# A change to a kernel

A Trainium2 kernel in raw Bass for eight cores. Each change is traced through the code before it is run; then its result is given, and at the end why.

## The inputs

From the reference program:

~~~python
D_MODEL = 2048
BATCH = 2
SEQ = 4096
DEPTH = 4
PLE_DIM = 256
ATTN_WIDTH = D_MODEL // 2
POOL_WIDTH = D_MODEL - ATTN_WIDTH
HEAD_DIM = 64
N_HEADS = ATTN_WIDTH // HEAD_DIM
N_KV_HEADS = max(1, N_HEADS // 8)
KV_GROUP = N_HEADS // N_KV_HEADS
WINDOW = 128
BLOCK = WINDOW
POOL_WINDOWS = (2, 4, 8, 16)
N_POOL_GROUPS = len(POOL_WINDOWS)
POOL_GROUP_DIM = POOL_WIDTH // N_POOL_GROUPS
REL_BUCKETS = 32
REL_MAX_DIST = 128
LN_EPS = 1e-5
DEEPNORM_ALPHA = (2.0 * DEPTH) ** 0.25
DEEPNORM_BETA = (8.0 * DEPTH) ** -0.25
Q_COLS = N_HEADS * HEAD_DIM
KV_COLS = N_KV_HEADS * HEAD_DIM
SPLIT_SIZES = (Q_COLS, KV_COLS, KV_COLS, ATTN_WIDTH, POOL_WIDTH, POOL_WIDTH)
SPLIT_POINTS = tuple(int(c) for c in np.cumsum(SPLIT_SIZES)[:-1])
IN_COLS = int(sum(SPLIT_SIZES))
def setup_inputs(seed: int = 0) -> dict:
    key = jax.random.key(seed)
    ks = jax.random.split(key, 14)
    f32 = jnp.float32
    x = jax.random.normal(ks[0], (BATCH, SEQ, D_MODEL), f32)
    p = jax.random.normal(ks[1], (DEPTH, BATCH, SEQ, PLE_DIM), f32)
    w_in = jax.random.normal(ks[2], (DEPTH, D_MODEL, IN_COLS), f32) * D_MODEL ** -0.5
    b_in = jax.random.normal(ks[3], (DEPTH, IN_COLS), f32) * 0.02
    w_out = jax.random.normal(ks[4], (DEPTH, D_MODEL, D_MODEL), f32) * (D_MODEL ** -0.5 * DEEPNORM_BETA)
    attn_sinks = jax.random.normal(ks[5], (DEPTH, N_HEADS), f32) * 0.5
    rel_bias = jax.random.normal(ks[6], (REL_BUCKETS, N_HEADS), f32) * 0.1
    w_pool = jax.random.normal(ks[7], (DEPTH, N_POOL_GROUPS, POOL_GROUP_DIM, POOL_GROUP_DIM), f32) * POOL_GROUP_DIM ** -0.5
    pool_scale = 1.0 + 0.1 * jax.random.normal(ks[8], (DEPTH, POOL_WIDTH), f32)
    w_ple = jax.random.normal(ks[9], (DEPTH, PLE_DIM, D_MODEL), f32) * PLE_DIM ** -0.5
    w_gate_ple = jax.random.normal(ks[10], (DEPTH, D_MODEL, D_MODEL), f32) * D_MODEL ** -0.5
    ln_gain = 1.0 + 0.02 * jax.random.normal(ks[11], (DEPTH, D_MODEL), f32)
    ln_bias = 0.02 * jax.random.normal(ks[12], (DEPTH, D_MODEL), f32)
    return {"x": x, "p": p, "w_in": w_in, "b_in": b_in, "w_out": w_out,
            "attn_sinks": attn_sinks, "rel_bias": rel_bias, "w_pool": w_pool,
            "pool_scale": pool_scale, "w_ple": w_ple, "w_gate_ple": w_gate_ple,
            "ln_gain": ln_gain, "ln_bias": ln_bias}
~~~

## The kernel

This version passes the check below. Parts that the changes do not touch are left out, as marked.

~~~python
import math
from contextlib import ExitStack
import numpy as np
import concourse.bass as bass
import concourse.mybir as mybir
from concourse.bass_utils import run_bass_kernel_spmd
F32 = mybir.dt.float32
BF16 = mybir.dt.bfloat16
U8 = mybir.dt.uint8
I32 = mybir.dt.int32
AF = mybir.ActivationFunctionType
ALU = mybir.AluOpType
AX = mybir.AxisListType
ESZ = {F32: 4, BF16: 2, U8: 1, I32: 4}
D = 2048
DC = 16
DEPTH = 4
B, S = 2, 4096
NCORES = 8
CHUNK = 1024
HALO = 512
T = CHUNK + HALO
NBLK = T // 128
KEEP = (NBLK - 1) * 128
ALPHA = (2.0 * DEPTH) ** 0.25
LN_EPS = 1e-5
SPLIT = 7
POOL_WINDOWS = (2, 4, 8, 16)
BIG = 1e30
NA = 34
CHUNK_AT = {"k": 0, "v": 1, "q": 2, "ga": 10, "u": 18, "gp": 26}
C_Q, C_K, C_GA, C_U, C_GP, C_PS, C_GAIN, C_BIAS, NCOL = 0, 8, 9, 17, 25, 33, 41, 57, 73
NSLOT = 5
ARENA_BYTES = 211456
class Arena:
    def __init__(self, tensor, size):
        self.t = tensor
        self.size = size
        self.top = 0
    def alloc(self, nbytes):
        off = (self.top + 31) // 32 * 32
        self.top = off + nbytes
        assert self.top <= self.size, ("SBUF arena overflow", self.top, self.size)
        return off
    def view(self, off, shape, dtype):
        n = int(np.prod(shape)) * ESZ[dtype]
        v = self.t[:, off:off + n].bitcast(dtype)
        if len(shape) == 1:
            return v
        names = "abcde"[:len(shape)]
        pat = "p (" + " ".join(names) + ") -> p " + " ".join(names)
        kw = {names[i]: shape[i] for i in range(len(shape) - 1)}
        return v.rearrange(pat, **kw)
    def new(self, shape, dtype):
        n = int(np.prod(shape)) * ESZ[dtype]
        off = self.alloc(n)
        return self.view(off, shape, dtype)
class Signal:
    def __init__(self, nc, stack, name, keys):
        self.sem = stack.enter_context(nc.semaphore(name))
        self.at = {k: i + 1 for i, k in enumerate(keys)}
        self.n = 0
    def __getitem__(self, key):
        return self.sem, self.at[key]
    def up(self, key):
        self.n += 1
        assert self.at[key] == self.n, key
        return self.sem, 1
class Landing:
    def __init__(self, nc, stack, name):
        self.sem = stack.enter_context(nc.semaphore(name))
        self.n = 0
    def up(self):
        self.n += 1
        return self.sem, 16
    def nth(self, n):
        return self.sem, 16 * n
ADD_AT = 3
NROOT = 15
class Slot:
    def __init__(self, kind, idx):
        self.kind, self.idx = kind, idx
        self.map = []
        self.square, self.add, self.part, self.root = [], [], [], []
        self.score, self.turn, self.value = [], [], []
class Pass:
    def __init__(self, l, half):
        self.l, self.half = l, half
        self.b0, self.b1 = (l + 1, SPLIT) if half == "A" else (SPLIT, NBLK)
        self.nb = self.b1 - self.b0
        self.cross = self.nb == 5 and l > 0
        self.ringed = not self.cross and self.nb > 4
        self.deep = 3 if self.cross else 2
        self.N = 128 * self.nb
        self.hal = 128 if half == "A" else 0
        self.wide = self.hal + self.N
        self.x0 = 128 * (self.b0 - 1)
        self.key0 = 0 if half == "A" else 1
        self.edge = 128 * (4 - self.b0) if half == "A" else None
        self.subs = [(j, i) for j in range(8) for i in range(self.nb)]
        seq = [("k", 0), ("v", 0), ("q", 0)]
        for j in range(4):
            a = "u" if j % 2 == 0 else "gp"
            ab = (j, j + 1) if j % 2 == 0 else (j - 1, j)
            seq += [(a, ab[0]), ("ga", j), ("g", 2 * j), (a, ab[1]), ("q", j + 1), ("g", 2 * j + 1)]
        seq += [("u", 4), ("ga", 4), ("g", 8), ("q", 5), ("u", 5), ("g", 9), ("ga", 5), ("gp", 4), ("q", 6), ("g", 10), ("gp", 5),
                ("ga", 6), ("g", 11), ("q", 7), ("u", 6), ("g", 12), ("ga", 7), ("u", 7), ("g", 13), ("gp", 6), ("g", 14),
                ("gp", 7), ("g", 15)]
        self.slots = [Slot(*k) for k in seq]
        last = len(seq) - 1
        at_slot = {(s.kind, s.idx): n for n, s in enumerate(self.slots)}
        for jb, with_chunk in enumerate([("ga", 1), ("q", 2), ("ga", 3), ("q", 4), ("q", 6), ("ga", 6)]):
            self.slots[at_slot[with_chunk]].map.append(jb)
        self.slots[-1].map = [6, 7]
        for d in range(16):
            self.slots[2 + d].square.append(d)
            self.slots[ADD_AT + d].add.append(d)
        for k in range(3):
            at = (19, 24, 30)[k]
            self.slots[at].part.append(k)
            for i in range(4):
                self.slots[at + i].root += [(k, 4 * i + m) for m in range(4) if 4 * i + m < NROOT]
        self.late = []
        at = 2
        for n, (j, i) in enumerate(self.subs):
            if self.nb > 5:
                at = n + 3 - (n > 10) - (n > 33)
            else:
                at = max(at + 1, at_slot["q", j] + 1, 3 + n * 42 // (len(self.subs) - 1))
            assert at > at_slot["q", j] and at + 3 > at_slot["ga", j]
            self.slots[at].score.append(n)
            self.slots[min(at + 2, last)].turn.append(n)
            to = at + (4 if self.cross else 3)
            (self.slots[to].value if to <= last else self.late).append(n)
def pool_steps(p):
    return [2 + 2 * (pg + 2) + (2 if p.half == "A" else 0) - (0 if p.half == "A" else 1) for pg in range(4)]
def splits(n):
    return [(a, min(a + 512, n)) for a in range(0, n, 512)]
def build_program(n_layers):
    L = n_layers
    assert L == DEPTH
    nc = bass.Bass("TRN2", target_bir_lowering=False)
    def dram(name, shape, kind="ExternalInput"):
        return nc.dram_tensor(name, list(shape), F32, kind=kind).ap()
    xT_d = dram("xT", [DC, 128, T])
    pT_d = dram("pT", [L, 128, 2, T])
    wA_d = dram("wA", [L, NA, 128, 2048])
    wP_d = dram("wP", [L, 4, 128, 512])
    wG_d = dram("wG", [L, DC, 128, 2048])
    wO_d = dram("wO", [L, DC, 128, 2048])
    wE_d = dram("wE", [L, DC, 128, 256])
    cols_d = dram("cols", [128, L * NCOL])
    sink_d = dram("sink", [128, L * 16])
    vbias_d = dram("vbias", [128, L * 128])
    bias_d = dram("bias", [128, 16 * 256])
    mask_d = dram("mask", [128, 256])
    flag_d = dram("flag", [128, 8])
    invc_d = dram("invc", [128, 64])
    ident_d = dram("ident", [128, 128])
    out_d = dram("outT", [DC, 128, CHUNK], kind="ExternalOutput")
    stack = ExitStack()
    arena_t = stack.enter_context(nc.sbuf_tensor("arena", [128, ARENA_BYTES], U8))
    psum_t = stack.enter_context(nc.psum_tensor("psum", [128, 8, 512], F32))
    A = Arena(arena_t, ARENA_BYTES)
    x_off = A.alloc(DC * KEEP * 4)
    X = A.view(x_off, [DC, KEEP], F32)
    rxh = A.alloc(24576)
    rab = A.alloc(24576)
    ET = A.new([16, 256], BF16)
    KT = A.new([2, 7 * 128], BF16)
    VT = A.new([7, 2, 128], BF16)
    WS = A.new([NSLOT, 2048], BF16)
    Q_off = A.alloc(2 * 1280)
    SC = A.new([2, 2, 257], F32)
    PR = A.new([2, 2, 256], BF16)
    PTT = A.new([2, 2, 256], BF16)
    gt_off = A.alloc(4 * 2560)
    u_off = A.alloc(2624)
    t_off = A.alloc(2 * 1344)
    pt_off = A.alloc(2560)
    WE = A.new([2, 256], BF16)
    WP = A.new([512], BF16)
    COLS = A.new([L, NCOL], F32)
    HALF = A.new([L, 24], F32)
    SINK = A.new([L, 8, 2], F32)
    VB = A.new([2, 128], F32)
    FLAG = A.new([8], F32)
    NEGF = A.new([1], F32)
    INVC = A.new([4, 16], F32)
    IDF = A.new([128], F32)
    IDENT = A.new([128], BF16)
    ONEF = A.new([128], F32)
    ONE = A.new([2], BF16)
    NEGM = A.new([2, 2], F32)
    SUM = A.new([2, 2], F32)
    REC = A.new([2, 2], F32)
    UC = A.new([8, 16], F32)
    ST = A.new([16], F32)
    VAR, TMP, RS, MR = (A.new([8], F32) for _ in range(4))
    def ring(s):
        return psum_t[:, 2 * s:2 * s + 2, :].rearrange("p a b -> p (a b)")
    score_bank = psum_t[:, 4, :]
    spare_banks = [psum_t[:, 5 - k:7 - k, :].rearrange("p a b -> p (a b)") for k in range(2)]
    turn_bank = psum_t[:, 6, 0:256].bitcast(BF16).rearrange("p (a b) -> p a b", a=2)
    stat_bank = psum_t[:, 6, :]
    sums_bank = psum_t[:, 5, :].rearrange("p (a b) -> p a b", a=2)
    value_bank = psum_t[:, 7, :]
    passes = [Pass(l, h) for l in range(L) for h in "AB"]
    first, final = passes[0], passes[-1]
    no = {p: i for i, p in enumerate(passes)}
    def prev(p):
        return passes[no[p] - 1] if no[p] else None
    def xh(p, dc, a, b):
        if p is first:
            return A.view(x_off, [DC, KEEP * 2], BF16)[:, dc, KEEP * 2 - p.wide + a:KEEP * 2 - p.wide + b]
        return A.view(rxh, [DC, p.wide], BF16)[:, dc, a:b]
    def ab(p, j):
        return A.view(rab, [DC, p.N], BF16)[:, j, :]
    def big_tile(p, k):
        if p is first:
            return A.view(gt_off + k * 3072 if k < 3 else rxh, [768], F32)
        return A.view(gt_off + k * 2560, [p.N], F32)
    def gate_a(p, j):
        return big_tile(p, j % 2)
    def th_tile(p):
        return big_tile(p, 2)
    def gate_p(p, jb):
        return big_tile(p, 3 if jb < 7 else 0)
    def q_tile(p, j):
        if p is first:
            return A.view(rxh + 3072 + (j % 2) * 1536, [768], BF16)
        return A.view(Q_off + (j % 2) * 1280, [p.N], BF16)
    def u_tile(p):
        return A.view(rxh + 6144 if p is first else u_off, [16 + p.N], F32)
    def t_tile(p, k):
        if p is first:
            return A.view(rxh + 9312 + k * 1600, [400], F32)
        return A.view(t_off + k * 1344, [336], F32)
    def p_tile(p):
        return A.view(rxh + 12544 if p is first else pt_off, [2, p.N], BF16)
    def y_tile(k, dch):
        return A.view(gt_off + k * 2560, [2, final.N], BF16)[:, dch % 2, :]
    def diag_tile(k):
        return A.view(gt_off + 5120 + k * 2560, [final.N], F32)
    def sums(q, k):
        if q is first:
            return A.view((rxh, rab)[k] + 20480, [6, 128], F32)
        if q is final:
            return A.view((gt_off + 5120, rab + 20480)[k], [q.nb, 128], F32)
        return X[:, 5 * k:5 * k + q.nb, 0:128]
    def squares(q, d):
        if q is first:
            return [(0, 4, A.view(rxh + 23552, [4, 128], BF16)), (4, 6, A.view(rab + 23552, [2, 128], BF16))]
        at = 128 * (d % 2)
        return [(0, q.nb, A.view(x_off, [DC, KEEP * 2], BF16)[:, 10:10 + q.nb, at:at + 128])]
    def root_tile(q, k, n):
        if q is first:
            return A.view((rxh, rab)[k] + 23552, [2, 128], F32)[:, 0:n, :]
        return X[:, 10 + 2 * k:10 + 2 * k + n, 0:128]
    def blocks(v):
        return v.rearrange("p (a b) -> p a b", b=128)
    def stat_parts(q):
        return [(a, min(a + 2, q.nb)) for a in range(0, q.nb, 2)]
    def diff_tile(p, j):
        return ab(p, 8 + (j + 2 if j < 6 else j))
    def edge_table(p):
        return A.view(rxh + 20480 if p is first else rab + 23552, [2, 256], BF16)
    def xrow(p, d):
        return X[:, d, p.x0:p.x0 + p.N]
    chunks, through = [], []
    for p in passes:
        for s in p.slots:
            chunks.append((p, s.kind, s.idx))
            through.append((p, s.kind, s.idx))
            if s.kind == "g" and p.ringed:
                through.append((p, "e", s.idx))
            through += [(p, "map", jb) for jb in s.map if jb == 6 or p.ringed and jb < 7]
        for d in range(DC):
            chunks.append((p, "o", d))
# ... lines 280 to 283 left out
    def bank(key):
        return ring(through_no[key] % 2) if key in through_no else spare_banks[1 if key[0].ringed else 0]
    def sig(name, keys):
        return Signal(nc, stack, name, list(keys))
# ... lines 288 to 293 left out
    sub_no = {k: i for i, k in enumerate(of_subs)}
    crossed = [(p, n) for p, n in of_subs if p.cross]
    straight = [(p, n) for p, n in of_subs if not p.cross]
    two_heads = [(p, n, hd) for p, n in of_subs for hd in range(2)]
    edges = [(p, n) for p, n in of_subs if p.half == "A" and p.b0 + p.subs[n][1] == 4]
    def normed_at(d):
        return [0, 1] if d == 0 else [d + 1] if d < DC - 1 else []
    def copied_at(q, d):
        if q is first and d in (13, 14):
            return [13, 14] if d == 14 else []
        return normed_at(d - 1) if d else []
    chunk_mm = sig("chunk_mm", chunks)
    ple_mm = sig("ple_mm", rows)
    map_mm = sig("map_mm", [(p, jb) for p in passes for jb in range(8)])
# ... lines 308 to 336 left out
    prob_out = sig("prob_out", two_heads)
# ... lines 338 to 356 left out
    NCONST = 6
    def last_sub(p):
        return p, len(p.subs) - 1
    def turned(key):
        if not key[0].cross:
            return turn_out[key]
        k = key[1] % 3
        return turn_in[k].nth(1 + [x for x in crossed if x[1] % 3 == k].index(key))
    def prob_tile(p, n):
        k = n % p.deep
        return PR[:, k] if k < 2 else A.view(rab + 21504, [2, 256], BF16)
    def turned_tile(p, n):
        k = n % p.deep
        return PTT[:, k] if k < 2 else A.view(rab + 20480, [2, 256], BF16)
    def values_through(p, n):
        if n >= p.deep:
            return value_mm[p, n - p.deep]
        return value_mm[last_sub(prev(p))] if prev(p) is not None else None
    def spare_users(p):
        order = []
        for s in p.slots:
            order += [("e", s.idx)] if s.kind == "g" and not p.ringed else []
            order += [("map", jb) for jb in s.map if jb == 7 or jb < 6 and not p.ringed]
            order += [("sum", k) for k in s.part if prev(p) is not None and k < len(stat_parts(prev(p)))]
        return order
    def sub_before(p, n, k=1):
        i = sub_no[p, n] - k
        return of_subs[i] if i >= 0 else None
    def pe_program(pe):
        def free_bank(key):
# ... lines 387 to 390 left out
            if kind == "k":
                pe.wait_ge(*k_out[p, 1])
            elif kind == "v":
                pe.wait_ge(*v_out[p])
            elif kind == "q":
                pe.wait_ge(*q_out[p, idx])
            elif kind == "u":
                pe.wait_ge(*u_out[p, idx])
            elif kind in ("ga", "gp"):
                pe.wait_ge(*gate_in[p, kind, idx])
            elif kind == "g":
                pe.wait_ge(*th_out[p, kind, idx])
            elif kind == "e":
                pe.wait_ge(*ple_sum[p, idx])
            elif kind == "map":
                pe.wait_ge(*b_out[p, idx])
            elif kind == "o":
                pe.wait_ge(*y_out[p, idx])
            else:
                pe.wait_ge(*spread_out[kind])
        def weights(key):
            n = chunk_no[key]
            pe.wait_ge(*w_in[n % NSLOT].nth(n // NSLOT + 1))
            return WS[:, n % NSLOT, :].rearrange("p (a b) -> p a b", a=DC)
        def wide_chunk(p, key, a, b):
            free_bank(key)
            W = weights(key)
            out = bank(key)
            if key[1] == "k" and no[p] >= 2:
                pe.wait_ge(*xh_out[p, DC - 1])
            for dc in range(DC):
                if key[1] == "k" and no[p] < 2 and dc % 2 == 0:
                    pe.wait_ge(*xh_in[p, dc // 2].nth(1))
                for c, d in splits(b - a):
                    mm = pe.matmul(out[:, c:d], lhsT=W[:, dc, :], rhs=xh(p, dc, a + c, a + d), start=(dc == 0), stop=(dc == DC - 1))
            mm.then_inc(*chunk_mm.up(key))
        def v_chunk(p):
            key = (p, "v", 0)
            free_bank(key)
            W = weights(key)
            out = bank(key)
            for i in range(p.wide // 128):
                for dc in range(DC):
                    mm = pe.matmul(out[:, i * 128:(i + 1) * 128], lhsT=xh(p, dc, i * 128, (i + 1) * 128), rhs=W[:, dc, :],
                                   start=(dc == 0), stop=(dc == DC - 1))
            mm.then_inc(*chunk_mm.up(key))
        def out_chunk(p, d):
            key = (p, "o", d)
            free_bank(key)
            W = weights(key)
            out = bank(key)
            order = [8, 9, 10, 11, 12, 13, 0, 1, 2, 3, 4, 5, 6, 14, 15, 7]
            for k, c in enumerate(order):
                if d == 0:
# ... lines 445 to 448 left out
                    if c == 0:
                        pe.wait_ge(*a_out[p, 7 * p.nb - 1])
                    if c == 7:
                        for n in p.late:
                            values(p, n)
                        pe.wait_ge(*a_out[last_sub(p)])
                for a, b in splits(p.N):
                    mm = pe.matmul(out[:, a:b], lhsT=W[:, c, :], rhs=ab(p, c)[:, a:b], start=(k == 0), stop=(k == DC - 1))
            mm.then_inc(*chunk_mm.up(key))
        def free_spare(p, user):
            users = spare_users(p)
            n = users.index(user)
            kind, k = users[n - 1]
            if n == 0:
                if no[p]:
                    pe.wait_ge(*b_out[prev(p), 7])
                    if not prev(p).cross:
                        pe.wait_ge(*turn_out[last_sub(prev(p))])
            elif kind == "e":
                pe.wait_ge(*ple_sum[p, k])
            elif kind == "map":
                pe.wait_ge(*b_out[p, k])
            else:
                pe.wait_ge(*root_step[prev(p), k, 1])
        def ple(p, d):
# ... lines 474 to 482 left out
            W = WE[:, n % 2, :].rearrange("p (a b) -> p a b", a=2)
# ... lines 484 to 487 left out
        def pool_map(p, jb):
            pg = jb // 2
            W = WP.rearrange("p (a b) -> p a b", a=2)
# ... lines 491 to 504 left out
        def scores(p, n):
# ... lines 506 to 511 left out
            if sub_before(p, n) is not None:
                pe.wait_ge(*score_in[sub_before(p, n) + (1,)])
            if n == 0 and no[p]:
                pe.wait_ge(*b_out[prev(p), 7])
            pe.matmul(score_bank, lhsT=q_tile(p, j)[:, i * 128:(i + 1) * 128], rhs=KT[:, :, i * 128:(i + 2) * 128], start=True,
                      stop=True).then_inc(*score_mm.up((p, n)))
        def turns(p, n):
            P = prob_tile(p, n)
            pe.wait_ge(*prob_out[p, n, 1])
            if n:
                pe.wait_ge(*turn_out[p, n - 1])
            elif prev(p) is not None:
                pe.wait_ge(*b_out[prev(p), 7])
            for hd in range(2):
                for kc in range(2):
                    cols = slice(kc * 128, (kc + 1) * 128)
                    mm = pe.transpose(out=turn_bank[:, hd, cols], in_=P[:, hd, cols], identity=IDENT)
            mm.then_inc(*turn_mm.up((p, n)))
        def values(p, n):
            j, i = p.subs[n]
            PT = turned_tile(p, n)
# ... lines 533 to 539 left out
            for kc in range(2):
                for hd in range(2):
                    mm = pe.matmul(value_bank[:, 0:128], lhsT=VT[:, i + kc, hd, :], rhs=PT[:, hd, kc * 128:(kc + 1) * 128],
                                   start=(kc == 0 and hd == 0), stop=(kc == 1 and hd == 1))
            mm.then_inc(*value_mm.up((p, n)))
        def stats(d):
            pe.wait_ge(*y_sq[d])
            if d == 0:
                pe.wait_ge(*b_out[final, 7])
            for k in range(2):
                for i in range(final.nb):
                    mm = pe.matmul(stat_bank[:, k * final.nb + i:k * final.nb + i + 1], lhsT=y_tile(k, d)[:, i * 128:(i + 1) * 128],
                                   rhs=ONE[:, 0:1], start=(d == 0 and k == 0 and i == 0), stop=(d == DC - 1), skip_group_check=True)
            mm.then_inc(*stat_mm.up(d))
        def spread(k):
            key = (final, ("r", "mr")[k], 0)
            free_bank(key)
            pe.wait_ge(*stat_step[14 + k])
            for a, b in splits(final.N):
                mm = pe.matmul(bank(key)[:, a:b], lhsT=ONEF, rhs=diag_tile(k)[:, a:b], start=True, stop=True)
            mm.then_inc(*spread_mm.up(key[1]))
        def sum_up(q, k):
            a, b = stat_parts(q)[k]
            if k == 0:
                pe.wait_ge(*row_sum[q, DC - 1, 1])
            free_spare(passes[no[q] + 1], ("sum", k))
            for i in range(2):
                mm = pe.matmul(sums_bank[:, i, 0:128 * (b - a)], lhsT=ONEF, rhs=sums(q, i)[:, a:b, :], start=True, stop=True)
            mm.then_inc(*sums_mm.up((q, k)))
        pe.wait_ge(*init["ident"])
        for p in passes:
            q = prev(p)
            for s in p.slots:
                if s.kind == "v":
                    v_chunk(p)
                elif s.kind == "k":
                    wide_chunk(p, (p, "k", 0), 0, p.wide)
                elif s.kind == "u":
                    wide_chunk(p, (p, "u", s.idx), max(p.hal - 16, 0), p.wide)
                else:
# ... lines 580 to 582 left out
                if s.kind == "g":
                    ple(p, s.idx)
                if not p.cross:
                    for n in s.turn:
                        turns(p, n)
# ... lines 588 to 591 left out
                for k in s.part:
                    if q is not None and k < len(stat_parts(q)):
                        sum_up(q, k)
            for d in range(DC):
                out_chunk(p, d)
                if p is final and d:
                    stats(d - 1)
        stats(DC - 1)
        spread(0)
        spread(1)
    def act_program(act):
        def col(p, k):
            return COLS[:, p.l, k:k + 1]
        def gate(p, kind, idx):
            key = (p, kind, idx)
            n = th_no[key]
            tile = gate_a(p, idx) if kind == "ga" else gate_p(p, idx)
            act.wait_ge(*chunk_mm[key])
            if kind == "ga" and idx > 1:
                act.wait_ge(*a_out[p, (idx - 1) * p.nb - 1])
            if kind == "gp" and 0 < idx < 7:
                act.wait_ge(*b_out[p, idx - 1])
            if kind == "gp" and idx == 7:
                act.wait_ge(*a_out[p, 7 * p.nb - 1])
            act.activation(out=tile, in_=bank(key)[:, 0:p.N], func=AF.Identity,
                           bias=col(p, (C_GA if kind == "ga" else C_GP) + idx)).then_inc(*gate_in.up(key))
# ... lines 618 to 621 left out
        def tanh(p, d):
            key = (p, "g", d)
            act.wait_ge(*chunk_mm[key])
            act.wait_ge(*th_done[th_users[th_no[key] - 1]])
            act.activation(out=th_tile(p), in_=bank(key)[:, 0:p.N], func=AF.Tanh, scale=0.5).then_inc(*th_out.up(key))
        def spread(k):
            name = ("r", "mr")[k]
            act.wait_ge(*spread_mm[name])
            act.activation(out=sums(final, 1 - k), in_=blocks(bank((final, name, 0))[:, 0:final.N]), func=AF.Copy).then_inc(*spread_out.up(name))
        def square(q, d):
            bufs = 1 if q is first else 2
            act.wait_ge(*y_out[q, d])
            if d >= bufs:
                act.wait_ge(*row_sum[q, d - bufs, 1])
            for a, b, place in squares(q, d):
                done = act.activation(out=place, in_=blocks(xrow(q, d))[:, a:b, :], func=AF.Square)
            done.then_inc(*row_sq.up((q, d)))
        def ln_final(q, d):
            act.wait_ge(*ln_sub[q, d])
            act.activation(out=xrow(q, d), in_=xrow(q, d), func=AF.Identity, bias=col(q, C_BIAS + d),
                           scale=col(q, C_GAIN + d)).then_inc(*ln_out.up((q, d)))
        act.wait_ge(*const_in.nth(NCONST))
        act.wait_ge(*init["half2"])
        for p in passes:
            q = prev(p)
            for s in p.slots:
                key = (p, s.kind, s.idx)
                if s.kind == "k":
                    act.wait_ge(*chunk_mm[key])
                    if p.half == "B":
                        act.wait_ge(*carry[q, "k"])
                    elif q is not None:
                        act.wait_ge(*score_mm[last_sub(q)])
                    elif no[p] == 0:
                        act.wait_ge(*init["zero"])
                    for hd in range(2):
                        half = slice(64 * hd, 64 * hd + 64)
                        act.activation(out=KT[half, hd, p.key0 * 128:p.key0 * 128 + p.wide], in_=bank(key)[half, 0:p.wide], func=AF.Identity,
                                       bias=COLS[half, p.l, C_K:C_K + 1]).then_inc(*k_out.up((p, hd)))
                elif s.kind == "q":
                    act.wait_ge(*chunk_mm[key])
                    if s.idx > 1:
                        act.wait_ge(*score_mm[p, (s.idx - 1) * p.nb - 1])
                    act.activation(out=q_tile(p, s.idx), in_=bank(key)[:, 0:p.N], func=AF.Identity,
                                   bias=col(p, C_Q + s.idx)).then_inc(*q_out.up((p, s.idx)))
                elif s.kind == "u":
                    act.wait_ge(*chunk_mm[key])
                    if s.idx:
                        act.wait_ge(*pool_step[p, s.idx - 1, pool_steps(p)[(s.idx - 1) // 2] - 1])
                    h = 0 if p.half == "A" else 16
                    act.activation(out=u_tile(p)[:, h:], in_=bank(key)[:, 0:16 - h + p.N], func=AF.Identity,
                                   bias=col(p, C_U + s.idx)).then_inc(*u_out.up((p, s.idx)))
                elif s.kind == "g":
                    tanh(p, s.idx)
                elif s.kind in ("ga", "gp"):
                    gate(p, s.kind, s.idx)
                for n in s.turn if not p.cross else []:
                    act.wait_ge(*turn_mm[p, n])
                    if values_through(p, n) is not None:
# ... lines 681 to 705 left out
    def dve_program(dve):
        def gate(p, kind, idx):
            key = (p, kind, idx)
            tile = gate_a(p, idx) if kind == "ga" else gate_p(p, idx)
            dve.wait_ge(*th_out[key])
            dve.scalar_tensor_tensor(out=tile, in0=th_tile(p), scalar=1.0, in1=tile, op0=ALU.add, op1=ALU.mult).then_inc(*th_done.up(key))
        def residual(p, d):
# ... lines 713 to 715 left out
            dve.scalar_tensor_tensor(out=th, in0=th, scalar=1.0, in1=bank((p, "e", d))[:, 0:p.N], op0=ALU.add,
                                     op1=ALU.mult).then_inc(*ple_sum.up((p, d)))
            if no[p] < 2 and d % 4 == 0:
                dve.wait_ge(*x_in[p, d // 4].nth(1))
            if no[p] >= 2:
# ... lines 721 to 724 left out
        def pool_mix(p, jb):
            key = (p, "map", jb)
            dve.wait_ge(*th_done[p, "gp", jb])
            dve.wait_ge(*map_mm[p, max(jb, 7) if jb >= 6 else jb])
            dve.scalar_tensor_tensor(out=ab(p, 8 + jb), in0=bank(key)[:, 0:p.N], scalar=HALF[:, p.l, 16 + jb:17 + jb],
                                     in1=gate_p(p, jb), op0=ALU.mult, op1=ALU.mult).then_inc(*b_out.up((p, jb)))
        def pooling(p, j, h):
# ... lines 732 to 735 left out
            H = p.N // 2
            def up():
                pooled.append(len(pooled))
                return pool_step.up((p, j, pooled[-1]))
            def done():
                return pool_step[p, j, pooled[-1]]
# ... lines 742 to 760 left out
            dve.scalar_tensor_tensor(out=out[:, h * H:(h + 1) * H], in0=src[:, 0:H], scalar=1.0 / w, in1=u[:, base:base + H],
                                     op0=ALU.mult, op1=ALU.subtract).then_inc(*up())
            if p.half == "A" and 0 <= p.edge - h * H < H:
                c = p.edge - h * H
                fix = t_tile(p, (pg + 1) % 2)[:, 0:16]
# ... lines 766 to 789 left out
        def score_norm(p, n):
            k = sub_no[p, n] % 2
            dve.wait_ge(*prob_exp[p, n, 1])
            dve.reciprocal(out=REC[:, k, :], in_=SUM[:, k, :]).then_inc(*prob_rec.up((p, n)))
            dve.wait_ge(*prob_rec[p, n])
            if n >= p.deep:
                dve.wait_ge(*(turned((p, n - p.deep)) if p.cross else turn_mm[p, n - p.deep]))
            elif prev(p) is not None:
                dve.wait_ge(*value_mm[last_sub(prev(p))])
            for hd in range(2):
                dve.tensor_scalar(out=prob_tile(p, n)[:, hd, :], in0=SC[:, k, hd, 0:256], scalar1=REC[:, k, hd:hd + 1], scalar2=None,
                                  op0=ALU.mult).then_inc(*prob_out.up((p, n, hd)))
        def attended(p, n):
            j, i = p.subs[n]
            cols = slice(i * 128, (i + 1) * 128)
            dve.wait_ge(*value_mm[p, n])
            dve.wait_ge(*th_done[p, "ga", j])
            dve.scalar_tensor_tensor(out=ab(p, j)[:, cols], in0=value_bank[:, 0:128], scalar=0.5, in1=gate_a(p, j)[:, cols],
                                     op0=ALU.mult, op1=ALU.mult).then_inc(*a_out.up((p, n)))
        def statistics():
            nb = final.nb
            def up(k):
                return stat_step.up(k)
            def need(k):
                dve.wait_ge(*stat_step[k])
            mean, var, r, tmp, mr = ST[:, 0:nb], VAR[:, 0:nb], RS[:, 0:nb], TMP[:, 0:nb], MR[:, 0:nb]
            dve.wait_ge(*stat_mm[DC - 1])
            dve.tensor_scalar(out=ST[:, 0:2 * nb], in0=stat_bank[:, 0:2 * nb], scalar1=1.0 / D, scalar2=None, op0=ALU.mult).then_inc(*up(0))
            need(0)
            dve.tensor_tensor(out=tmp, in0=mean, in1=mean, op=ALU.mult).then_inc(*up(1))
            need(1)
            dve.scalar_tensor_tensor(out=var, in0=ST[:, nb:2 * nb], scalar=4.0 * LN_EPS, in1=tmp, op0=ALU.add, op1=ALU.subtract).then_inc(*up(2))
            need(2)
            dve.tensor_scalar(out=r.bitcast(I32), in0=var.bitcast(I32), scalar1=-0.5, scalar2=float(0x5f3759df), op0=ALU.mult,
# ... lines 824 to 833 left out
        def diagonals():
            nb = final.nb
            dve.wait_ge(*stat_step[13])
            for k, v in enumerate((RS[:, 0:nb], MR[:, 0:nb])):
                dve.tensor_tensor(out=blocks(diag_tile(k)), in0=IDF.unsqueeze(1).broadcast_to([128, nb, 128]),
                                  in1=v.unsqueeze(2).broadcast_to([128, nb, 128]), op=ALU.mult).then_inc(*stat_step.up(14 + k))
        def root(q, k, i):
            a, b = stat_parts(q)[k]
# ... lines 842 to 847 left out
            else:
                dve.wait_ge(*root_step[q, k, i - 1])
                if i == 1:
                    done = dve.tensor_scalar(out=var, in0=two, scalar1=1.0 / D, scalar2=4.0 * LN_EPS, op0=ALU.mult, op1=ALU.add)
                elif i == 2:
                    done = dve.tensor_tensor(out=tmp, in0=mean, in1=mean, op=ALU.mult)
                elif i == 3:
                    done = dve.tensor_tensor(out=var, in0=var, in1=tmp, op=ALU.subtract)
                elif i == 4:
                    done = dve.tensor_scalar(out=r.bitcast(I32), in0=var.bitcast(I32), scalar1=-0.5, scalar2=float(0x5f3759df), op0=ALU.mult,
                                             op1=ALU.add)
                elif i == 14:
                    done = dve.tensor_tensor(out=mean, in0=mean, in1=var, op=ALU.mult)
                elif i % 3 == 2:
                    done = dve.tensor_tensor(out=tmp, in0=r, in1=r, op=ALU.mult)
                elif i % 3 == 0:
                    done = dve.scalar_tensor_tensor(out=tmp, in0=tmp, scalar=-0.5, in1=var, op0=ALU.mult, op1=ALU.mult)
                else:
# ... lines 866 to 882 left out
        def normalise(q, ds):
            k = len(stat_parts(q)) - 1
            for d in ds:
                dve.wait_ge(*(spread_out["r"] if q is final else root_step[q, k, 13]))
                dve.tensor_tensor(out=blocks(xrow(q, d)), in0=blocks(xrow(q, d)), in1=sums(q, 1)[:, 0:q.nb, :],
                                  op=ALU.mult).then_inc(*ln_mul.up((q, d)))
            for d in ds:
                dve.wait_ge(*(spread_out["mr"] if q is final else root_step[q, k, 14]))
                dve.wait_ge(*ln_mul[q, d])
                dve.tensor_tensor(out=blocks(xrow(q, d)), in0=blocks(xrow(q, d)), in1=sums(q, 0)[:, 0:q.nb, :],
                                  op=ALU.subtract).then_inc(*ln_sub.up((q, d)))
        dve.memset(ONE, 1.0).then_inc(*init.up("one"))
# ... lines 895 to 906 left out
        for p in passes:
            q = prev(p)
            scored, half_done = [], None
            for s in p.slots:
# ... lines 911 to 915 left out
                if s.kind == "v":
                    dve.wait_ge(*chunk_mm[p, "v", 0])
                    if q is not None:
                        dve.wait_ge(*value_mm[last_sub(q)])
                    nv = p.wide // 128
                    if p.l >= 2 and p.half == "A":
                        dve.wait_ge(*vb_in[p.l].nth(1))
                    halves = VT.rearrange("p n a (b c) -> p n (a b) c", b=2)[:, p.key0:p.key0 + nv, 0:4:3, :]
                    dve.tensor_tensor(out=halves, in0=bank((p, "v", 0))[:, 0:p.wide].rearrange("p (n a c) -> p n a c", n=nv, a=2),
                                      in1=VB[:, p.l % 2, :].rearrange("p (a c) -> p a c", a=2).unsqueeze(1).broadcast_to([128, nv, 2, 64]),
                                      op=ALU.add).then_inc(*v_out.up(p))
                elif s.kind == "ga":
                    gate(p, "ga", s.idx)
                elif s.kind == "gp":
                    gate(p, "gp", s.idx)
                elif s.kind == "g":
                    residual(p, s.idx)
                if p is first and s.kind == "q" and s.idx == 0:
                    dve.wait_ge(*table_in.nth(2))
                    dve.scalar_tensor_tensor(out=ET, in0=ET, scalar=8.0, in1=PR[:, 0, 0, :].unsqueeze(1).broadcast_to([128, 16, 256]), op0=ALU.mult,
# ... lines 936 to 956 left out
            if p.half == "A":
                dve.wait_ge(*score_mm[last_sub(p)])
                dve.tensor_copy(out=KT[:, :, 0:128], in_=KT[:, :, p.N:p.N + 128]).then_inc(*carry.up((p, "k")))
                dve.wait_ge(*value_mm[last_sub(p)])
                dve.tensor_copy(out=VT[:, 0, :, :], in_=VT[:, p.nb, :, :]).then_inc(*carry.up((p, "v")))
            nx = passes[no[p] + 1] if 1 <= no[p] < len(passes) - 1 else None
            def next_copy(k):
                a = nx.x0 - nx.hal
                dve.wait_ge(*ln_out[q, k])
                if q is first and k >= 13:
                    dve.wait_ge(*ln_sub[q, DC - 1])
                dve.tensor_copy(out=xh(nx, k, 0, nx.wide), in_=X[:, k, a:a + nx.wide]).then_inc(*xh_out.up((nx, k)))
            for d in range(DC):
                if q is not None:
                    normalise(q, normed_at(d))
                if nx is not None:
                    for k in copied_at(q, d):
                        next_copy(k)
                dve.wait_ge(*chunk_mm[p, "o", d])
                dve.wait_ge(*th_done[p, "g", DC - 1])
                dve.scalar_tensor_tensor(out=xrow(p, d), in0=bank((p, "o", d))[:, 0:p.N], scalar=2.0, in1=xrow(p, d), op0=ALU.mult,
                                         op1=ALU.add).then_inc(*y_out.up((p, d)))
        statistics()
        diagonals()
        for d in range(0, DC, 2):
            normalise(final, [d, d + 1])
    def pool_program(pool):
        def load(key):
            p, kind, idx = key
            n = chunk_no[key]
            if n >= NSLOT:
                pool.wait_ge(*chunk_mm[chunks[n - NSLOT]])
            src = wG_d[p.l, idx] if kind == "g" else wO_d[p.l, idx] if kind == "o" else wA_d[p.l, CHUNK_AT[kind] + idx]
            pool.dma_start(out=WS[:, n % NSLOT, :], in_=src).then_inc(*w_in[n % NSLOT].up())
        def x_copy(p, k):
            for_two = xT_d[2 * k:2 * k + 2, :, (p.b0 * 128 - p.hal):p.b1 * 128].rearrange("a p t -> p a t")
            if p is first:
                dst = A.view(x_off, [DC, KEEP * 2], BF16)[:, 2 * k:2 * k + 2, KEEP * 2 - p.wide:]
            else:
                dst = A.view(rxh, [DC, p.wide], BF16)[:, 2 * k:2 * k + 2, :]
            pool.dma_start(out=dst, in_=for_two).then_inc(*xh_in[p, k].up())
        for p in passes:
            for s in p.slots:
                key = (p, s.kind, s.idx)
                if s.kind == "g":
                    if s.idx == 0:
                        if p is not first:
                            pool.wait_ge(*ple_mm[prev(p), DC - 1])
                        pool.dma_start(out=p_tile(p), in_=pT_d[p.l][:, :, p.b0 * 128:p.b1 * 128]).then_inc(*pt_in.up())
                    n = DC * no[p] + s.idx
                    if n >= 2:
                        pool.wait_ge(*ple_mm[rows[n - 2]])
                    pool.dma_start(out=WE[:, n % 2, :], in_=wE_d[p.l, s.idx]).then_inc(*we_in[n % 2].up())
                if s.kind == "gp" and s.idx % 2 == 1:
                    n = 4 * no[p] + s.idx // 2
                    if n:
                        pool.wait_ge(*map_mm[passes[(n - 1) // 4], 2 * ((n - 1) % 4) + 1])
                    pool.dma_start(out=WP, in_=wP_d[p.l, s.idx // 2]).then_inc(*wp_in.up())
                load(key)
                if p is first and s.kind == "k":
                    for k in range(8):
                        x_copy(p, k)
                if p is first and s.kind == "u" and s.idx == 0:
                    pool.dma_start(out=ET.rearrange("p a b -> p (a b)"), in_=bias_d).then_inc(*table_in.up())
                    pool.dma_start(out=PR[:, 0, 0, :], in_=mask_d).then_inc(*table_in.up())
            for d in range(DC):
                load((p, "o", d))
                if p is first and d == 4:
                    pool.wait_ge(*ple_mm[p, DC - 1])
                    pool.wait_ge(*b_out[p, 7])
                    pool.wait_ge(*score_mm[last_sub(p)])
                if p is first and 4 <= d < 12:
                    x_copy(passes[1], d - 4)
    def sp_program(sp):
        for dst, src in ((COLS.rearrange("p a b -> p (a b)"), cols_d), (SINK.rearrange("p a b c -> p (a b c)"), sink_d),
                         (VB.rearrange("p a b -> p (a b)"), vbias_d[:, 0:256]), (FLAG, flag_d),
                         (INVC.rearrange("p a b -> p (a b)"), invc_d), (IDF, ident_d)):
            sp.dma_start(out=dst, in_=src).then_inc(*const_in.up())
        for p in passes[:2]:
            for k in range(4):
                if k:
                    sp.wait_ge(*chunk_mm[p, "g", 4 * k - 4])
                elif p is first:
                    sp.wait_ge(*chunk_mm[p, "k", 0])
                else:
                    sp.wait_ge(*chunk_mm[first, "g", DC - 1])
                sp.dma_start(out=X[:, 4 * k:4 * k + 4, p.x0:p.x0 + p.N],
                             in_=xT_d[4 * k:4 * k + 4, :, p.b0 * 128:p.b1 * 128].rearrange("a p t -> p a t")).then_inc(*x_in[p, k].up())
        def turn(p, n):
            sp.wait_ge(*prob_out[p, n, 1])
            if values_through(p, n) is not None:
                sp.wait_ge(*values_through(p, n))
            sp.dma_start_transpose(out=turned_tile(p, n).rearrange("p a (b c) -> p (a b) c", b=2),
                                   in_=prob_tile(p, n).rearrange("p a b -> p (a b)")).then_inc(*turn_in[n % 3].up())
        for p in passes:
            if no[p] in (1, 3):
                l = (no[p] + 3) // 2
                sp.wait_ge(*v_out[p])
                sp.dma_start(out=VB[:, l % 2, :], in_=vbias_d[:, l * 128:(l + 1) * 128]).then_inc(*vb_in[l].up())
            if p.cross:
                for n in range(len(p.subs)):
                    turn(p, n)
        for p in passes[-2:]:
            for d in range(DC):
                sp.wait_ge(*ln_out[p, d])
                sp.dma_start(out=out_d[d][:, p.b0 * 128 - HALO:p.b1 * 128 - HALO], in_=xrow(p, d)).then_inc(*out_done.up())
        sp.wait_ge(*out_done.nth(2 * DC))
    block = stack.enter_context(nc.Block())
    block.tensor(pe_program)
    block.scalar(act_program)
    block.vector(dve_program)
    block.gpsimd(pool_program)
    block.sync(sp_program)
    stack.close()
    mybir.codegen_inst_isa_subclasses(nc)
    return nc
def _t5_bucket(dist):
    max_exact = 16
    d = np.maximum(dist, 0)
    d_f = np.maximum(d, 1).astype(np.float64)
    large = max_exact + (np.log(d_f / max_exact) / math.log(128 / max_exact) * (32 - max_exact)).astype(np.int64)
    large = np.minimum(large, 31)
    return np.where(d < max_exact, d, large)
def _const_tables():
    q = np.arange(128)[:, None]
    k = np.arange(256)[None, :]
    dist = q + 128 - k
    mask = np.where((dist >= 0) & (dist < 128), 0.0, -BIG).astype(np.float32)
    bucket = _t5_bucket(np.clip(dist, 0, 255))
    t = np.arange(16)
    std = np.zeros((4, 16), np.float32)
    head = np.zeros((4, 16), np.float32)
    for pg, w in enumerate(POOL_WINDOWS):
        std[pg] = 1.0 / w
        head[pg] = 1.0 / np.minimum(t + 1, w)
    return bucket, mask, std, head
def _pair_cols(j):
    return np.concatenate([64 * j + np.arange(64), 512 + 64 * j + np.arange(64)])
def _layer_weights(inp, l):
    w_in = np.asarray(inp["w_in"][l], np.float32)
    b_in = np.asarray(inp["b_in"][l], np.float32)
    def chunk(cols):
        w = w_in[:, cols]
        return w.reshape(DC, 128, 128).transpose(1, 0, 2).reshape(128, 2048)
    where = {"k": [1024 + np.arange(128)], "v": [1152 + np.arange(128)],
             "q": [_pair_cols(j) for j in range(8)], "ga": [1280 + _pair_cols(j) for j in range(8)],
             "u": [2304 + 128 * j + np.arange(128) for j in range(8)],
             "gp": [3328 + 128 * j + np.arange(128) for j in range(8)]}
    wA = np.empty((NA, 128, 2048), np.float32)
    cols = np.empty((128, NCOL), np.float32)
    for kind, lists in where.items():
        for j, c in enumerate(lists):
            wA[CHUNK_AT[kind] + j] = chunk(c)
    for j in range(8):
        cols[:, C_Q + j] = b_in[where["q"][j]]
        cols[:, C_GA + j] = b_in[where["ga"][j]]
        cols[:, C_U + j] = b_in[where["u"][j]]
        cols[:, C_GP + j] = b_in[where["gp"][j]]
        cols[:, C_PS + j] = np.asarray(inp["pool_scale"][l], np.float32)[128 * j:128 * j + 128]
    cols[:, C_K] = b_in[where["k"][0]]
    for d in range(DC):
# ... lines 1118 to 1121 left out
    def ochunks(w, kc):
        r = w.reshape(kc, 128, DC, 128).transpose(2, 1, 0, 3)
        return np.ascontiguousarray(r).reshape(DC, 128, kc * 128)
# ... lines 1125 to 1131 left out
_PROG_CACHE = {}
def _get_prog(n_layers):
    if n_layers not in _PROG_CACHE:
        _PROG_CACHE[n_layers] = build_program(n_layers)
    return _PROG_CACHE[n_layers]
def _run_layers(x_full, inp, layers):
# ... lines 1138 to 1150 left out
    sink = np.tile(np.concatenate([w[6] for w in lw])[None], (128, 1)).astype(np.float32)
    vbias = np.tile(np.concatenate([w[7] for w in lw])[None], (128, 1)).astype(np.float32)
    p_all = np.asarray(inp["p"], np.float32)
    in_maps = []
    for c in range(NCORES):
# ... lines 1156 to 1165 left out
        pT = np.ascontiguousarray(ps.transpose(0, 2, 1)).reshape(nl, 2, 128, T).transpose(0, 2, 1, 3)
        first = ch == 0
        in_maps.append({
            "xT": xT, "pT": np.ascontiguousarray(pT),
            "wA": wA, "wP": wP, "wG": wG, "wO": wO, "wE": wE,
            "cols": cols, "sink": sink, "vbias": vbias, "bias": bias, "mask": mask,
            "flag": np.full((128, 8), 0.0 if first else 1.0, np.float32),
            "invc": np.tile((inv_head if first else inv_std).reshape(1, 64), (128, 1)).astype(np.float32),
            "ident": np.eye(128, dtype=np.float32),
# ... lines 1175 to 1182 left out
def kernel(**inputs):
    x = np.asarray(inputs["x"], np.float32)
    return _run_layers(x, inputs, list(range(DEPTH)))
~~~

## The check

Each version is built for the chip and then run in the instruction-level simulator with its race detector on. The run must end, and the outputs must be finite and agree with the reference within bounds. A version can fail by a data race, a semaphore race, a deadlock, NaN or inf, wrong values, a read of memory that it has not written, or a refusal by the build. The simulator fills memory that was never written with NaN and refuses most reads of bytes that still belong to an earlier tile. The race detector takes semaphore waits and drains, with what follows from them, as order. Queue order serves between TensorE's matmuls and transposes, except in the row-tile case below; on another engine it does not order a compute instruction's write after an earlier compute instruction's read, whatever the distance. It also counts as data races, when nothing orders them, two engines on one PSUM bank and 32-partition quadrant, reads included; two matmuls from different row tiles of one tiling mode into one bank and quadrant; and two Pool instructions in which different Q7 cores both read or both write the same 16 partitions, the cores being counted from each operand's start partition. A wait on an engine's compute instruction covers its earlier compute instructions. Most reads of SBUF or PSUM bytes last written under another tensor's name are refused, padding included.

## Change 1, to the kernel above

~~~diff
--- before.py
+++ after.py
@@ -88,7 +88,7 @@
         self.l, self.half = l, half
         self.b0, self.b1 = (l + 1, SPLIT) if half == "A" else (SPLIT, NBLK)
         self.nb = self.b1 - self.b0
-        self.cross = self.nb == 5 and l > 0
+        self.cross = self.nb == 5
         self.ringed = not self.cross and self.nb > 4
         self.deep = 3 if self.cross else 2
         self.N = 128 * self.nb
@@ -1034,12 +1034,12 @@
             sp.dma_start(out=dst, in_=src).then_inc(*const_in.up())
         for p in passes[:2]:
             for k in range(4):
-                if k:
+                if p is not first:
+                    sp.wait_ge(*chunk_mm[first, "o", 4 * k])
+                elif k:
                     sp.wait_ge(*chunk_mm[p, "g", 4 * k - 4])
-                elif p is first:
+                else:
                     sp.wait_ge(*chunk_mm[p, "k", 0])
-                else:
-                    sp.wait_ge(*chunk_mm[first, "g", DC - 1])
                 sp.dma_start(out=X[:, 4 * k:4 * k + 4, p.x0:p.x0 + p.N],
                              in_=xT_d[4 * k:4 * k + 4, :, p.b0 * 128:p.b1 * 128].rearrange("a p t -> p a t")).then_inc(*x_in[p, k].up())
         def turn(p, n):
~~~

### Trace

1. Hunks in order.
 - `self.cross = self.nb == 5`: the `l > 0` term goes. It switches `cross`, `ringed` and `deep`, and through them `prob_tile`, `turned_tile`, `turned`, `spare_users`, `bank` and the SP `turn` loop.
 - SP loads of `X` for `passes[1]`: their waits become `chunk_mm[first, "o", 4 * k]`, k = 0..3.

2. Which passes change? NBLK = 12 and SPLIT = 7. Layer 0 A has blocks 1..7, nb = 6. Layer 0 B has 7..12, nb = 5. Layer 1 has 5 and 5, layer 2 has 4 and 5, layer 3 has 3 and 5. Only `passes[1]` (layer 0 B) changes: cross True, ringed False, deep 3, N = 640, prev = `first`.

3. Do the new load waits protect the old bytes? The destination is fp32 columns 768..1408 of four rows. `xh(first)` lies in bf16 columns 2816 - 896 = 1920..2816, which is fp32 960..1408. Its last readers are the "g" chunks of `first`. `chunk_mm` counts in PE order, and "o" 0 comes after "g" 15, so every reader is finished. `xrow(first)` is columns 0..768, disjoint. This closes.

4. Can the SP queue deadlock? It issues all eight loads before any `turn`. The last wait is "o" 12 of `first`, which needs only work of `first` and weight loads behind `chunk_mm`. The old waits on pass 1's "g" 8 would have held up the turns; the new ones do not. The VB load at no[p] = 1 waits for `v_out[p]`, before pass 1's scores. No cycle appears in the printed lines.

5. Spare banks: `passes[1]` now takes `spare_banks[0]`, banks 5 and 6. Its first user goes through `free_spare` with n == 0, which waits for `b_out[first, 7]` and, since `first` is not cross, `turn_out[last_sub(first)]`. That covers the old turn bank 6 and spare users. `sum_up` uses bank 5 and is placed in `spare_users`. No printed collision.

6. The third probability buffers: for n % 3 == 2, `prob_tile` is `A.view(rab + 21504, [2, 256], BF16)`, bytes 21504..22528 of rab, and `turned_tile` is 20480..21504. `ab(p, j)` takes 16 * 640 * 2 = 20480 bytes, so no overlap there. Who else uses the tail of rab during pass 1?

7. `sums(q, k)` for `q is first` returns `(rxh, rab)[k] + 20480` with [6, 128] fp32: 3072 bytes, so `sums(first, 1)` is rab 20480..23552. Both new tiles lie wholly inside it: the turned tile over blocks 0 and 1, the probability tile over blocks 2 and 3. For the earlier cross passes, q was never `first`, and `sums` then lay in `X` columns 0..128.

8. Are the lifetimes apart? In pass 1, q = `first`. `square` and `add` slots are 2..17 and 3..18; parts are at 19, 24, 30. `sum_up` reads `sums(q, i)`, and `normalise` reads `sums(q, 1)[:, 0:q.nb, :]` in the "o" phase. So `sums(first, 1)` is live from about slot 3 to the end of the pass. Scores of pass 1: n = 0 at slot 3, n = 1 at 4, n = 2 at max(5, 3, 3 + 84 // 39 = 5) = 5. Tiles with n = 2, 5, 8, ..., 38 fall throughout.

9. Is there an ordering that separates them? For n = 2, `turn` waits for `prob_out[p, 2, 1]` and, as n < deep, `value_mm[last_sub(first)]`. Neither waits for `row_sum` or `root_step`. The DMA then writes 20480..21504 while the row additions of slots 6, 7 and on update the same blocks. `score_norm` waits for `turned((p, 2))` only at n = 5. add_row is left out, yet nothing printed in `turn` could be ordered against additions that come later than `prob_out[p, 2, 1]`, and no additional DMA wait precedes n = 5 in the printed lines.

10. PE gives a second case: `sum_up` reads `sums(first, 1)` at slots 19, 24, 30, while later turns keep writing turned tiles there. `turn` has no wait on `sums_mm`. The Trainium skill's DMA page gives ordering only through the full completion semaphore, so queue position does not help.

11. Forecast: the load waits hold and no deadlock shows, but the third turn and probability buffers overlay the live variance sums of `first`. The overlap also corrupts values, but unordered DMA writes against the row additions come first, early in pass 1. A data race is expected.

Verdict before the run: it fails with a data race (chance of passing: 3 in 100).

### Result

The version failed with a data race.

~~~text
RaceCondition: Single-core race (core 0)
READ(arena) without proper synchronization with prior op WRITE(arena) which is DVE instruction #663, but this READ is only synchronized with DVE instructions through #662.
Prior Instruction I-25845 : DVE TensorScalarPtr out=[dt.bfloat16@arena_set+68096:[[105728, 128], [1, 256]]] in=[dt.float32@arena_set+44416:[[52864, 128], [1, 256]], dt.float32@arena_set+52648:[[52864, 128], [1, 1]]] op0=AluOpType.mult reverse0=False op1=AluOpType.bypass reverse1=False apply_transpose=False is_tensor_scalar_addr=False is_scalar_tensor_tensor=False is_tensor_tensor_scan=False negate_second_output=False  update:S[prob_out]++1
Current Instruction I-25856 : DVE TensorTensor out=[dt.float32@arena_set+33792:[[52864, 128], [1, 512]]] in=[dt.float32@arena_set+33792:[[52864, 128], [1, 512]], dt.bfloat16@arena_set+56832:[[105728, 128], [1, 512]]] op=AluOpType.add 
~~~

## Trying a fix

Steps 6 to 9 found this fault. DVE #663 writes `prob_tile` at bf16 68096, `rab + 21504`; the current add covers 512 fp32 from 33792, `rab + 20480`, inside `sums(first, 1)`. `deep` must not reach 3 while those sums live, so `passes[1]` needs two buffers, in `PR` and `PTT`.

~~~diff
--- before.py
+++ after.py
@@ -91,5 +91,5 @@
         self.cross = self.nb == 5
         self.ringed = not self.cross and self.nb > 4
-        self.deep = 3 if self.cross else 2
+        self.deep = 3 if self.cross and l > 0 else 2
         self.N = 128 * self.nb
         self.hal = 128 if half == "A" else 0
~~~

With depth 2 both tile functions of passes[1] stay in PR and PTT, away from the sums; cross stays True, so SP still turns. Reuse waits follow deep: score_norm waits for turn n - 2, SP for value_mm n - 2. The three turn_in semaphores remain valid. The new risk is a cycle: score_norm n now needs values n - 4, placed no later than slot of score n. Left-out PE lines could matter, but no cycle shows. Chance of passing: 77 in 100.

The patched version passed the check.

The run confirms that two buffers keep `passes[1]` clear of the sums, and that no cycle shows in the simulator, which the forecast left open over left-out lines; the patched version was not run on a chip. It cures the fault, keeps the SP transposes and load waits, and gives up the third buffers there. "`deep` must not reach 3" is too strong: a third pair in free bytes would also serve.

## Why change 1 failed

The message's rule decides the case: a DVE read of an earlier DVE write needs a wait or an explicit drain. The Trainium skill's VectorE page says of the chip that the DRAIN does not make a same-engine read-after-write safe between two consecutive DVE ops. A wait would not save the values, since probabilities replace live sums of squares; a chip is harmed. Before the change, `l > 0` kept this pass at `deep` 2.

The trace in hindsight. The forecast was right. Step 7 decided it, placing the probability tile over blocks 2 and 3 of `sums(first, 1)`.

Step 10 is too wide in "at slots 19, 24, 30, while later turns keep writing turned tiles there": `stat_parts` gives blocks 0-1, 2-3 and 4-5, so only the slot 19 part reads the turned tile's blocks.

Step 11 is false in "unordered DMA writes against the row additions come first": the reported pair is a DVE probability write and a DVE add.

Step 9's use of add_row rested on left-out lines; the message now shows that addition. Step 9 is false as worded in "no additional DMA wait precedes n = 5": `score_norm` waits for `turned((p, 0))` at n = 3 and `turned((p, 1))` at n = 4, though neither covers the transpose of n = 2. The DMA conflict and the slot 19 conflict were not run to a report; with `deep` 2 the patched version has neither. Its pass leaves no race or deadlock from steps 3 to 5 in the simulator.

To carry over. When a pass is moved into a mode with extra buffers, compute the byte ranges those buffers take and compare them with everything live in that particular pass, including special cases such as `q is first` that the mode never met before.
